# A change to a kernel

A Trainium2 kernel in raw Bass. Each change is traced through the code before it is run; then its result is given, and at the end why.

## The inputs

From the reference program:

~~~python
D_MODEL = 1024
BATCH = 1
SEQ = 512
DEPTH = 1
CTX_LEN = 256
GRID_W = 64
ROPE_THETA = 10000.0
NORM_EPS = 1e-6
Q_BLOCK = 128
A_HEADS = 4
A_HEAD_DIM = 64
A_WIDTH = A_HEADS * 2 * A_HEAD_DIM
B_HEADS = 8
B_NOPE = 64
B_ROPE = 32
B_VDIM = 64
B_Q_RANK = 256
B_KV_RANK = 128
B_WIDTH = B_HEADS * B_VDIM
MIX_WIDTH = A_WIDTH + B_WIDTH
IN_WIDTH = 3 * A_WIDTH + B_Q_RANK + B_KV_RANK + B_ROPE
SPLIT_POINTS = (A_WIDTH, 2 * A_WIDTH, 3 * A_WIDTH, 3 * A_WIDTH + B_Q_RANK,
                3 * A_WIDTH + B_Q_RANK + B_KV_RANK)
FFN_HIDDEN = -(-8 * D_MODEL // (3 * 256)) * 256
DEPTH_2 = 2
HEAD_DIM = 64
A_HEADS_2 = 8
A_KV_HEADS = 2
NB_KH_MAX = 8
NB_KW = 16
C_HEADS = 16
C_KV_HEADS = 2
C_WINDOW = 128
D_FF = 2816
CONV_W = 3
LN_EPS = 1e-5
RMS_EPS = 1e-6
NEG = -1e30
DN_ALPHA = (2 * DEPTH_2) ** 0.25
DN_BETA = (8 * DEPTH_2) ** -0.25
N_EVEN = (DEPTH_2 + 1) // 2
N_ODD = DEPTH_2 // 2
A_Q = A_HEADS_2 * HEAD_DIM
A_KV = A_KV_HEADS * HEAD_DIM
B_W = B_HEADS * HEAD_DIM
def setup_inputs(seed=0):
    out = dict(first_inputs(seed))
    for name, value in second_inputs(seed + 1).items():
        if name != "x":
            out[name + "_2"] = value
    return out
def setup_inputs(seed=0):
    import zlib
    import numpy as np
    out = dict(_drawn_inputs(seed))
    spreads = {}
    factors = {'b_ada': 4.52,
     'q_a_norm': 8.0,
     'kv_a_norm': 8.0,
     'w_q_up': 2.722,
     'diff_lambda': 4.334,
     'diff_subln': 6.333,
     'ctx_2': 5.414,
     'ada_b_2': 5.933,
     'ev_q_gain_2': 8.0,
     'ev_k_gain_2': 8.0,
     'ev_rpb_2': 8.0,
     'od_sink_2': 8.0,
     'ffn_conv_b_2': 8.0}
    for name, (base, spread) in spreads.items():
        noise = np.random.default_rng([zlib.crc32(name.encode()), seed]).standard_normal(out[name].shape)
        drawn = base * np.exp(spread * noise) if base else spread * noise
        out[name] = __import__('jax').numpy.asarray(drawn.astype(out[name].dtype))
    for name, factor in factors.items():
        out[name] = (out[name] * factor).astype(out[name].dtype)
    return out
~~~

## The kernel

This version passes the check below. Parts that the changes do not touch are left out, as marked.

~~~python
import math
from contextlib import ExitStack
import numpy as np
import concourse.bass as bass
from concourse import mybir
F32 = mybir.dt.float32
F32R = mybir.dt.float32r
ALU = mybir.AluOpType
ACT = mybir.ActivationFunctionType
AX = mybir.AxisListType
P = 128
D = 1024
# ... lines 13 to 18 left out
LAT, CTX, ALL = (2, 3, 4, 5), (0, 1), (0, 1, 2, 3, 4, 5)
# ... lines 20 to 42 left out
    def up(self, key=0):
        self.n += self.unit
        self.at[key] = self.n
        return self.sem, self.unit
# ... lines 47 to 51 left out
    def wait_ge(self, sem, value):
        if value > self.had.get(sem.name, 0):
            self.had[sem.name] = value
            self.e.wait_ge(sem, value)
class Count:
    def wait_ge(self, *a, **k):
        return self
# ... lines 59 to 87 left out
class Kit:
    def __init__(self, nc, t, out, ctx):
# ... lines 90 to 94 left out
        self.X = sb("X", 6144)
# ... lines 96 to 113 left out
        self.PS = ctx.enter_context(nc.psum_tensor("PS", [P, 8, 512], F32))
        self.att, self.split_att, self.ff = [], [], []
# ... lines 116 to 160 left out
        self.pe_score = sig("pe_score")
        self.pe_pt = sig("pe_pt")
        self.pe_side = sig("pe_side")
        self.pe_inv = sig("pe_inv")
        self.pe_out = sig("pe_out")
# ... lines 166 to 188 left out
        self.dv_max = sig("dv_max")
        self.dv_p = sig("dv_p")
        self.dv_ptc = sig("dv_ptc")
# ... lines 192 to 217 left out
        self.ac_exp = sig("ac_exp")
        self.ac_ptc = sig("ac_ptc")
        self.ac_sink = sig("ac_sink")
        self.ac_inv = sig("ac_inv")
        self.ac_out = sig("ac_out")
# ... lines 223 to 242 left out
        self.bank = {}
# ... lines 244 to 246 left out
    def rows(self, name):
# ... lines 248 to 255 left out
    def ps(self, key):
        return self.PS[:, self.bank.get(key, 0), :]
# ... lines 258 to 280 left out
    def residue(self, L, i):
        return self.att[L]["HT"][:, i * 1024:(i + 1) * 1024]
# ... lines 283 to 297 left out
    def attended(self, L, it):
        x = slice(it["col"] * P, (it["col"] + 1) * P)
# ... lines 300 to 316 left out
    def p_place(self, L, p, j):
        o = p % 2 * 1536 + j * 768
        return self.att[L]["HT"][:, o:o + 768]
    def pt_place(self, L, p, j):
        o = 3072 + p % 2 * 1536 + j * 768
        return self.att[L]["HT"][:, o:o + 768]
# ... lines 323 to 406 left out
    def g_made(self, L, j, v):
        return [self.dv_g(([x[:2] for x in ADA].index((L, j)), v, 1))]
    def gate(self, v, j):
        o = (2 * v + (j == 5)) * 1024
        return self.G[:, o:o + 1024]
    def ln_gain(self, stage, L):
        return self.LOW if stage == "a" else self.att[2]["HT"][:, 4096:6144] if L == 1 else self.ff[L]["LG"]
    def window(self, nk):
# ... lines 415 to 425 stand in the diff
            return self.X[:, o:o + 768]
        return self.att[0]["HT"][:, n % 6 * 768:(n % 6 + 1) * 768]
# ... lines 428 to 436 stand in the diff
        return [x(key) for x in (self.pe_end, self.dv_end, self.ac_end, self.pl_end)]
ADA = ([(0, 1, True), (0, 2, False), (0, 3, False), (0, 4, False), (0, 5, False)] + [(1, j, True) for j in range(6)]
       + [(2, 0, True), (2, 1, True)] + [(2, j, False) for j in range(2, 6)])
ADA_LOAD = (1, 2, 3, 10)
FEATURES = tuple((f, x) for f in range(4) for x in ((LAT, CTX) if f % 2 == 0 else (CTX, LAT)))
PROJ = [
    [("k", 512, 512, ALL), ("b", 1792, 160, CTX), ("b", 1536, 416, LAT), ("q", 0, 512, LAT), ("v", 1024, 512, ALL)],
    [("kva", 512, 256, ALL), ("qa", 0, 512, ALL), ("kb", 1280, 512, FEATURES), ("qb", 768, 512, FEATURES), ("vb", 1792, 512, ALL)],
# ... lines 445 to 498 left out
def sync_program(k, e, w):
    t = k.t
    free = [[] for _ in range(6)]
    ada_free = [[], []]
    count = [0]
    def load(L, slot, key, src, a, b):
        for s in free[slot]:
# ... lines 506 to 525 left out
    def project(L):
        for pi, (kind, c0, n, tts) in enumerate(PROJ[L]):
            for h in range(2):
# ... lines 529 to 531 left out
                free[h] = [k.dv_plo((L, pi, h, 1))]
        for slot in range(2, 6):
            free[slot] = [k.pe_proj((L, UNITS[L][-1][0]))]
    def w_out(L, n):
        for h in range(2):
            load(L, h, ("wo", L, n), wk(t[W_OUT[L]], 4 * h, 4, 512 * n, 512), 4, 512)
            free[h] = [k.dv_wolo((L, n, h, 1))]
    def ffn(L, bg):
        def fetch(pi):
# ... lines 541 to 545 left out
            free[pi % 2] = [k.dv_wlo((L, pi, 1))]
# ... lines 547 to 552 left out
    def neighbourhood(h):
        if h >= 4:
            w.wait_ge(*k.dv_max((1, last_biased(h - 4), h % 2)))
# ... lines 556 to 558 left out
    def first(h):
        kind, c0, n, _ = PROJ[0][0]
        load(0, h, (0, 0), wk(t[W_IN[0]], 4 * h, 4, c0, n), 4, n)
        free[h] = [k.dv_plo((0, 0, h, 1))]
    free[1] = [k.pe_shift("first")]
# ... lines 564 to 570 left out
    for g in range(2):
        load(0, 2 + 2 * g, ("qup", g), wk(t["w_q_up"], 0, 2, 384 * g, 384), 2, 384)
        free[2 + 2 * g] = [k.pe_proj(("qup", g, 5))]
        load(0, 3 + 2 * g, ("kvup", g), wk(t["w_kv_up"], 0, 1, 512 * g, 512), 1, 512)
        free[3 + 2 * g] = [k.pe_proj(("kvup", g, 5))]
# ... lines 576 to 595 left out
def tensor_program(k, e, w):
    PS, ident, ones = k.PS, k.ident, k.ones
    rot = {"set": list(range(8)), "n": 0}
    freed = [[] for _ in range(8)]
# ... lines 600 to 602 left out
        k.bank[key] = b
        return b
    def bank_free(b):
        for s in freed[b]:
# ... lines 607 to 611 left out
    def ada(first, last):
        rows = []
        for i in range(first, last):
            layer, j, _ = ADA[i]
            ada_columns(rows)
# ... lines 617 to 619 left out
            for v in vecs(i):
                if j not in (2, 5):
                    b, a = take(("ada rows", i, v)), k.ACC[:, v * 1024:(v + 1) * 1024]
# ... lines 623 to 626 left out
                    freed[b] = [k.dv_ada_rows((i, v))]
                    rows.append((i, v, layer, j))
            yield
            for v in vecs(i):
                if j in (2, 5):
                    a = k.ACC[:, v * 1024:(v + 1) * 1024]
                    w.wait_ge(*k.dv_ada((i, 7, v)))
                    for h in range(2):
# ... lines 635 to 637 left out
                        freed[b] = [k.dv_g((i, v, h))]
            yield
        ada_columns(rows)
        yield
    def ada_columns(rows):
        for i, v, layer, j in rows:
# ... lines 644 to 648 left out
            freed[b] = [k.dv_mod((layer, v, j))]
        rows.clear()
# ... lines 651 to 653 left out
    def turn_x(L, vec, tts, cs=range(8)):
        w.wait_ge(*k.con_in())
        for c in cs:
# ... lines 657 to 661 left out
            freed[b] = [k.dv_ht((L, vec, c)) if c % 2 else k.ac_ht((L, vec, c))]
    def turn_ahead(L):
        vec, tts = (1, CTX) if L == 1 else (0, LAT)
        for c in range(8):
# ... lines 666 to 674 left out
            freed[b] = [k.ac_ht((L, vec, c))]
# ... lines 676 to 687 left out
    def turn(L, u, kind, tt):
        base = scratch(L, u)
        if kind == "b":
            if tt >= 2:
# ... lines 692 to 696 left out
                freed[b] = [k.dv_turned(("cq", u))]
# ... lines 698 to 700 left out
            freed[b] = [k.dv_turned((L, u))]
# ... lines 702 to 707 left out
        freed[b] = [k.dv_turned((L, u)) if turned_by_dve(L, u) else k.ac_turned((L, u))]
# ... lines 709 to 712 left out
    def features(L, pi, h, out, f, tts, wh, wl):
        hh, hl = k.ht(L)
        x, t, vec = slice(f * P, (f + 1) * P), slice(tts[0] * P, (tts[-1] + 1) * P), int(tts[0] < 2)
# ... lines 716 to 724 left out
    def project(L):
# ... lines 726 to 728 left out
        for pi, (kind, c0, n, tts) in enumerate(PROJ[L]):
            parts = [[x.rearrange("p (a b) -> p a b", a=4) for x in k.weights(L, h, n)] for h in range(2)]
            pairs = unit_pairs(L, pi)
            for pair in pairs:
                if kind in ("kb", "qb"):
                    bs = [take(("proj", L, x[0])) for x in pair]
                    for h in range(2):
                        for b, (u, _, _, (f, tts)) in zip(bs, pair):
                            m = features(L, pi, h, PS[:, b, 0:len(tts) * P], f, tts, *parts[h])
                            if h == 1:
                                m.then_inc(*k.pe_proj.up((L, u)))
                                freed[b] = bank_after(L, u, kind, None)
# ... lines 741 to 755 left out
                for h in range(2):
                    wh, wl = parts[h]
                    for b, (u, _, _, tt) in zip(bs, pair):
                        s = slice(tt * P, (tt + 1) * P)
# ... lines 760 to 767 left out
                        if h == 1:
                            m.then_inc(*k.pe_proj.up((L, u)))
                            freed[b] = bank_after(L, u, kind, tt)
                            if u == pair[0][0] and kind == "qa":
                                turn_late(L, late[1:])
                    if h == 0:
# ... lines 774 to 778 left out
                        if pair in values[2:]:
                            first_heads.scores(1)
                if pair in values[1:2]:
                    keys_ready(0)
                    first_heads.scores(0)
# ... lines 784 to 798 left out
    class Att:
        def __init__(self, name, n_pt):
            self.name, self.n_pt, self.n, self.outs = name, n_pt, 0, 0
            for b in range(6):
                for s in freed[b]:
                    w.wait_ge(*s)
            self.item = {}
        def score(self, mm):
            n = self.n
            S = k.scores(self.name, n)
            self.n += 1
            if n >= 2:
                w.wait_ge(*k.ac_exp((self.name, n - 2)))
            for c, width, l, r in mm:
                m = e.matmul(S[:, c:c + width], l, r, start=True, stop=True)
            m.then_inc(*k.pe_score.up((self.name, n)))
        def turn(self, i, at, ready):
            T = PS[:, 4:6, :].rearrange("p b n -> p (b n)")
            Pt = k.att[0]["HT"][:, at * 768:(at + 1) * 768]
            for h, a in enumerate((0, 4)):
                w.wait_ge(*ready)
                prior = self.item.get(("turned", h))
                if prior is not None:
                    w.wait_ge(*(k.dv_ptc((self.name, prior)) if h else k.ac_ptc((self.name, prior))))
                for c in range(a, min(6, a + 4)):
                    m = e.transpose(T[:, c * P:(c + 1) * P], Pt[:, c * P:(c + 1) * P], ident)
                m.then_inc(*k.pe_pt.up((self.name, i, h)))
                self.item[("turned", h)] = i
        def out_pair(self, p, n_p, vs):
# ... lines 828 to 830 left out
            for s in freed[b]:
                w.wait_ge(*s)
            for j in range(2):
                w.wait_ge(*k.ac_ptc((self.name, 2 * p + j)))
                w.wait_ge(*k.dv_ptc((self.name, 2 * p + j)))
            for c in range(6):
                for j in range(2):
                    o = (n_p + (2 * p + j) % self.n_pt) * 768 + c * P
                    m = e.matmul(PS[64 * j:64 * j + 64, b, 0:P], vs[j](c), k.att[0]["HT"][:, o:o + P],
                                 start=c == 0, stop=c == 5)
            m.then_inc(*k.pe_out.up((self.name, p)))
            freed[b] = [k.ac_out((self.name, p))]
        def close(self):
            for b in range(4):
                freed[b] = [k.ac_exp((self.name, self.n - 1))]
            freed[4] = [k.ac_ptc((self.name, self.item[("turned", 0)]))]
            freed[5] = [k.dv_ptc((self.name, self.item[("turned", 1)]))]
    class PairAtt:
        def __init__(self, name, L, n_p, n_pt):
            self.name, self.n_p, self.n_pt, self.HT = name, n_p, n_pt, k.att[L]["HT"]
# ... lines 851 to 894 stand in the diff
        N = len(items)
        def free(b):
            for s in freed[b]:
                w.wait_ge(*s)
        def score(p):
            it = items[p]
            big = it["nk"] > 512
            for b in range(it["bank"], it["bank"] + (3 if big else 2)):
                free(b)
            for j, c, n, q, kt in it["mm"]:
                if big and j == 1 and c < it["nk"] - 512:
                    w.wait_ge(*k.pe_side((L, p)))
                m = e.matmul(k.pair_scores(it, j)[:, c:c + n], q, kt, start=True, stop=True)
                if big and j == 0 and c >= 512:
                    m.then_inc(*k.pe_side.up((L, p)))
            m.then_inc(*k.pe_score.up((L, p)))
            if big:
                for b in range(3):
                    freed[b] = [k.ac_exp((L, p, 0)), k.ac_exp((L, p, 1))]
            else:
                for j in range(2):
                    freed[it["bank"] + j] = [k.ac_exp((L, p, j))]
        def turn(p, u):
            unit = turned_units(items[p])[u]
            for r in range(2):
                free(5 + r)
            for i, (j, o) in enumerate(unit):
                w.wait_ge(*k.ac_exp((L, p, j)))
                for r in range(2):
                    q = slice(64 * r, 64 * r + 64)
                    m = e.transpose(PS[:, 5 + r, 64 * i:64 * i + 64], k.p_place(L, p, j)[q, o:o + P], ident[q, q])
            m.then_inc(*k.pe_pt.up((L, p, u)))
            freed[5], freed[6] = [k.ac_ptc((L, p, u))], [k.dv_ptc((L, p, u))]
        def inverse(p):
            free(7)
# ... lines 930 to 935 left out
        def result(p):
# ... lines 937 to 940 left out
            for c in range(n):
                w.wait_ge(*k.ac_ptc((L, p, c // 4)))
                w.wait_ge(*k.dv_ptc((L, p, c // 4)))
# ... lines 944 to 946 left out
            m.then_inc(*k.pe_out.up((L, p)))
            freed[7] = [k.dv_out((L, p))]
# ... lines 949 to 958 left out
    def pairs(a, items, bg):
        flat = [(p, j) for p in range(len(items)) for j in range(2)]
        def late_turn(n):
            a.turn(n, n % 5, k.dv_p((a.name, n)))
# ... lines 963 to 977 left out
    def w_out(L, bg):
        for x in (k.dv_end, k.ac_end, k.pl_end):
            w.wait_ge(*x(("att", L)))
        for i, n in out_order(L):
# ... lines 982 to 984 left out
            for c in range(8):
                wh, wl = k.out_weights(L, n, c // 4)
                x = slice(c * P, (c + 1) * P)
# ... lines 988 to 994 left out
            freed[b] = [k.dv_yg(("wo", L, tt, n))]
# ... lines 996 to 999 left out
    def turn_mid(L, f, cs, banks):
        for c in cs:
            if c < banks:
                b = take(("fx", L, f, c))
            else:
                b = k.bank[("fx", L, f, c)] = k.bank[("fx", L, f, c - banks)]
                for s in freed[b]:
# ... lines 1007 to 1011 left out
            freed[b] = [k.dv_y(("fx", L, f, c)) if c % 2 else k.ac_y(("fx", L, f, c))]
    def ffn(L, bg):
# ... lines 1014 to 1019 left out
        def up_freed(pi, gi):
            bs = [k.bank["up", L, pi, gi, j] for j in range(2)]
            if L == 0:
                freed[bs[0]], freed[bs[1]] = [k.ac_y((L, pi, gi))], [k.dv_y((L, pi, gi))]
            else:
                freed[bs[0]], freed[bs[1]] = [k.dv_y((L, pi, gi, 0))], [k.dv_y((L, pi, gi, 1))]
        def first_up(wh, wl):
# ... lines 1027 to 1030 left out
            if L != 1:
                bs = [take(("up", L, 0, 0, j)) for j in range(2)]
                for f in range(2):
                    if f:
                        turn_mid(L, 1, range(8), 6)
                    for c in range(8):
                        for j in range(2):
                            m = piece(f, bs[j], slice(256 * f, 256 * f + 256), j, c)
# ... lines 1039 to 1043 left out
            for c in range(8):
                m = piece(0, b, slice(0, 512), 0, c)
            m.then_inc(*k.pe_up.up((L, 0, 0, 0)))
            b = take(("up", L, 0, 0, 1))
            for c in range(8):
                if c == 4:
                    turn_mid(L, 1, range(4), 4)
                m = piece(0, b, slice(0, 512), 1, c)
# ... lines 1052 to 1055 left out
            for c in range(8):
                for j in range(2):
                    m = piece(1, bs[j], slice(0, 256), j, c)
# ... lines 1059 to 1061 left out
        def up(pi, gi, wh, wl):
            T = len(groups[gi][1]) * P
            for j in range(2):
                b = take(("up", L, pi, gi, j))
                out = PS[:, b, 0:T] if L == 1 else PS[:, b, :].rearrange("p (f t) -> p f t", f=2)
                for c in range(8):
                    w.wait_ge(*k.dv_wlo((L, pi, c // 4)))
                    m = three(out, wh, wl, j, c, k.fed_group(L, "HH", gi, c), k.fed_group(L, "HL", gi, c))
                m.then_inc(*k.pe_up.up((L, pi, gi, j)))
            up_freed(pi, gi)
        def down(pi, gi, tt, b, c, units, us):
# ... lines 1073 to 1075 left out
            s = slice((tt - groups[gi][1][0]) * P, (tt - groups[gi][1][0] + 1) * P)
# ... lines 1077 to 1086 left out
        for pi, q in enumerate(plan):
# ... lines 1088 to 1100 left out
            if g < len(chunks) - 1:
# ... lines 1102 to 1109 left out
                for gi, (vec, tts) in enumerate(groups):
                    for tt in tts:
# ... lines 1112 to 1114 left out
                        if c + n == len(us):
                            m.then_inc(*k.pe_down.up((L, g, h, tt)))
                            freed[bs[tt]] = [k.dv_yg((L, g, h, tt))]
                        elif (gi, tt) == (len(groups) - 1, tts[-1]):
                            m.then_inc(*k.pe_down.up((L, pi)))
            elif h == 1:
# ... lines 1121 to 1125 left out
                for gi, (vec, tts) in enumerate(groups):
                    for tt in tts:
                        for hh in range(2):
# ... lines 1129 to 1133 left out
                            freed[b] = [k.dv_x((L, g, hh, tt)) if L == 2 else k.dv_yg((L, g, hh, tt))]
            step(bg, ffn_steps(L, pi))
        step(bg, 100)
    def rows(j):
# ... lines 1138 to 1147 left out
    def columns(j):
        bs = [take(("shift", j, h)) for h in range(2)]
        w.wait_ge(*k.con_in())
        for c in range(8):
            w.wait_ge(*(k.dv_row(j) if c >= 4 else k.ac_row(j)))
            r = slice(64, 66) if c >= 4 else slice(0, 2)
# ... lines 1154 to 1160 left out
        freed[row_banks[j][0]], freed[row_banks[j][1]] = [k.ac_row(j)], [k.dv_row(j)]
# ... lines 1162 to 1188 left out
    e.drain().then_inc(*k.pe_end.up("A"))
    rot["set"], rot["n"] = list(range(8)), 0
    CQT, CKVT, _ = k.latents()
# ... lines 1192 to 1200 left out
        freed[b] = [k.dv_turned(("up", n)) if n % 2 else k.ac_turned(("up", n))]
# ... lines 1202 to 1207 left out
        freed[b] = [k.ac_cat(tt)]
# ... lines 1209 to 1223 left out
        freed[b] = [k.ac_plain(("up", n))]
# ... lines 1225 to 1237 left out
    for g in range(2):
        QB, KB, VB = b_views(k, g)
# ... lines 1240 to 1324 left out
def big_pair(q, keys):
    def cut(pieces, a, b):
        out, at = [], 0
        for kt in pieces:
            lo, hi = max(a, at), min(b, at + kt.shape[1])
            if lo < hi:
                out.append((lo, hi - lo, kt[:, lo - at:hi - at]))
            at += kt.shape[1]
        return out
    nk = sum(x.shape[1] for x in keys[0])
    first = cut(keys[0], 512, nk) + cut(keys[0], 0, 512)
    second = cut(keys[1], nk - 512, nk) + cut(keys[1], 0, nk - 512)
    return [(j, c, n, q[j], kt) for pieces in zip(first, second) for j, (c, n, kt) in enumerate(pieces)]
def small_pair(q, keys):
    out, at = [], 0
    for pieces in zip(*keys):
# ... lines 1341 to 1343 left out
def layer1_items(k):
    QA, KA, VA = k.reg(1, 0, 3072, 4), k.reg(1, 3072, 3840), k.reg(1, 3840, 4608, 6)
    QB, KB, VB = k.reg(1, 4608, 7680, 4), k.reg(1, 7680, 10752, 4), k.reg(1, 10752, 13824, 6)
# ... lines 1347 to 1351 left out
    def wide_qk(hp, tt):
        rows = [slice(64 * s, 64 * s + 64) for s in range(2)]
        return [QA[r, hp, tt * P:(tt + 1) * P] for r in rows], [KA[r, :] for r in rows]
    def near_qk(hp, tt):
        rows = [slice(64 * s, 64 * s + 64) for s in range(2)]
# ... lines 1357 to 1391 left out
def layer2_items(k):
    QA, KA, VA = k.reg(2, 0, 4096, 8), k.reg(2, 4096, 4864), k.reg(2, 4864, 5632, 6)
    out = []
    for hp in range(8):
        for tt in (3, 2, 4, 5):
# ... lines 1397 to 1399 left out
            rows = [slice(64 * s, 64 * s + 64) for s in range(2)]
# ... lines 1401 to 1418 left out
def layer0_items(k):
    out = []
    for g in range(2):
        QB, KB, VB = b_views(k, g)
        for hp in range(2):
            for tt in LAT:
                hs = (2 * hp, 2 * hp + 1)
                mm = []
                for h in hs:
                    q, kt = QB[:, h, (tt - 2) * P:(tt - 1) * P], KB[:, h, :]
# ... lines 1429 to 1473 left out
def vector_program(k, e, w):
    PS, X = k.PS, k.X
    def ada(first, last):
        rows = []
        for i in range(first, last):
# ... lines 1479 to 1496 left out
            for v in vecs(i):
                if j not in (2, 5):
                    w.wait_ge(*k.pe_ada_rows((i, v)))
                    e.tensor_copy(k.ACC[:, v * 1024:v * 1024 + 256], k.ps(("ada rows", i, v))[:, 0:256]).then_inc(*k.dv_ada_rows.up((i, v)))
# ... lines 1501 to 1626 left out
        ps, base = k.ps(("proj", L, u)), scratch(L, u) if has_turn(L, u) else 0
# ... lines 1628 to 1729 left out
    def largest(name, n, nk):
        e.tensor_reduce(k.small("att", n), k.scores(name, n)[:, 0:nk], AX.X, ALU.max, negate=True).then_inc(*k.dv_max.up((name, n)))
    def first_maxima(i):
        w.wait_ge(*k.pe_score(("A", i)))
# ... lines 1734 to 1737 left out
    def total_inverse(name, n):
        w.wait_ge(*k.ac_exp((name, n)))
        e.reciprocal(k.small("att", n, 2), k.small("att", n, 1)).then_inc(*k.dv_rstd.up((name, n)))
    def normal(name, L, n, nk, n_p):
# ... lines 1742 to 1744 left out
        e.tensor_scalar(p, p, k.small("att", n, 2), None, ALU.mult).then_inc(*k.dv_p.up((name, n)))
    def mix(i):
        ta, r2, rho = k.small("att", 2 * i, 1), k.small("att", 2 * i + 1, 2), k.small("att", 2 * i + 1, 3)
        pa, pb = k.a_place(2 * i), k.a_place(2 * i + 1)
        w.wait_ge(*k.ac_exp(("A", 2 * i + 1)))
        both = k.small("att", 2 * i, 0, 8).rearrange("p (n j) -> p n j", n=2)
        e.reciprocal(both[:, :, 2], both[:, :, 1]).then_inc(*k.dv_rstd.up(("A", i)))
        w.wait_ge(*k.dv_rstd(("A", i)))
        e.tensor_scalar(rho, r2, ta, k.NLT[:, 0:1], ALU.mult, ALU.mult).then_inc(*k.dv_rstd.up(("A", i, "rho")))
        w.wait_ge(*k.dv_rstd(("A", i, "rho")))
        e.scalar_tensor_tensor(out=pa, in0=pb, scalar=rho, in1=pa, op0=ALU.mult, op1=ALU.add).then_inc(*k.dv_p.up(("A", i)))
    def pt_tail(name, L, n, nkt, n_p, n_pt):
# ... lines 1757 to 1759 left out
        w.wait_ge(*k.pe_pt((name, n, 1)))
        if n >= n_pt:
            w.wait_ge(*k.pe_out((name, (n - n_pt) // 2)))
        e.tensor_copy(k.att[L]["HT"][:, o + 512:o + nkt * P], PS[:, k.turned_banks(name) + 1, 0:nkt * P - 512]).then_inc(*k.dv_ptc.up((name, n)))
# ... lines 1764 to 1769 left out
    def pairs(name, L, bg):
        items = items_of(k, L)
        n = 0
        for p, it in enumerate(items):
            for j in range(2):
                if n >= 3:
                    pt_tail(name, L, n - 3, items[(n - 3) // 2]["nkt"], 5, 3)
                w.wait_ge(*k.pe_score((name, n)))
# ... lines 1778 to 1787 left out
    def woven_pairs(L):
        items = items_of(k, L)
        N = len(items)
        def largest_of(p, j):
            it = items[p]
            S, low = k.pair_scores(it, j), k.pair(p, "low", j, it["nq"], 2)
            w.wait_ge(*k.pe_score((L, p)))
# ... lines 1795 to 1806 left out
            m.then_inc(*k.dv_max.up((L, p, j)))
        def inverse(p):
            n = 2 * items[p]["nq"]
            for j in range(2):
                w.wait_ge(*k.ac_exp((L, p, j)))
# ... lines 1812 to 1814 left out
        def result(p):
            it = items[p]
            w.wait_ge(*k.pe_out((L, p)))
# ... lines 1818 to 1820 left out
        def turned_p(p, u):
            it = items[p]
            if u > last_turned(it):
                return
            w.wait_ge(*k.pe_pt((L, p, u)))
            if p >= 2:
                w.wait_ge(*k.pe_out((L, p - 2)))
            e.tensor_copy(*half_turned(k, L, p, it, u, 1)).then_inc(*k.dv_ptc.up((L, p, u)))
# ... lines 1829 to 1858 left out
    def rms(key, tt, ready, gain=None, src=None):
# ... lines 1860 to 1991 left out
    def ffn(L, bg):
# ... lines 1993 to 2020 left out
        def after(tt):
            g = len(chunks) - 1
            ready = [x_added(k, L, g, h, tt) for h in range(2)]
            if L == 0:
                rms(("fin", tt), tt, ready + [k.lg_in[0](("f", 0))], F["LG"][:, 0:1024])
            elif tt in LAT:
                layer_norm("f", L, tt, ready)
# ... lines 2028 to 2063 left out
        def last_scaled(tt):
# ... lines 2065 to 2068 left out
            for h in range(2):
                s = slice(h * 512, h * 512 + 512)
# ... lines 2071 to 2087 left out
                    ps = [k.ps(("up", L, pi, gi, j)) for j in range(2)]
# ... lines 2089 to 2174 left out
    LT, lt, lam4 = k.reg(0, 0, 128), k.small("lam", 0, 0, 2), k.rows("lam").rearrange("p (a c b) -> p a c b", a=2, c=2)
# ... lines 2176 to 2180 left out
    for j in range(2):
# ... lines 2182 to 2184 left out
        for v in (1, 0):
            for h in range(2):
                x = slice(4 * h, 4 * h + 4)
                m = e.scalar_tensor_tensor(out=k.mod(0, v, j)[:, x], in0=k.ps(("shift", j, h))[:, v + 8 * h:8 * h + 8:2], scalar=float(j),
                                           in1=k.cols("ba", 8 * j, 8)[:, x], op0=ALU.add, op1=ALU.add)
            m.then_inc(*k.dv_mod.up((0, v, j)))
        if j == 0:
            split(0, 0, 0)
    w.wait_ge(*k.ac_lam())
    e.tensor_tensor(k.NLT[:, 0:1], lt[:, 1:2], lt[:, 0:1], ALU.subtract).then_inc(*k.dv_lam.up("diff"))
    w.wait_ge(*k.dv_lam("diff"))
    e.tensor_scalar(k.NLT[:, 0:1], k.NLT[:, 0:1], -LAM_INIT, None, ALU.add).then_inc(*k.dv_lam.up("neg"))
    e.tensor_scalar(k.NLT[:, 1:2], k.cols("sub"), 1.0 - LAM_INIT, None, ALU.mult).then_inc(*k.dv_lam.up("sub"))
# ... lines 2198 to 2216 stand in the diff
        w.wait_ge(*k.ac_sq(("cat", i)))
        e.tensor_reduce(ss[:, 4 * i:4 * i + 4], heads(k.att[0]["HT"][:, 512 * i:512 * i + 512], 4), AX.X,
                        ALU.add).then_inc(*k.dv_sum.up(("cat", i)))
    def cat_scaled(i):
        cat = heads(k.x(LAT[i])[:, 0:512], 4)
        w.wait_ge(*k.dv_rstd("cat"))
        e.tensor_tensor(cat, cat, bc_in(sr[:, 4 * i:4 * i + 4], 128), ALU.mult).then_inc(*k.dv_sub.up(("cat", LAT[i])))
    def turned_up(n):
        g, i, _ = up_unit(n)
        QB, KB, VB = b_views(k, g)
# ... lines 2227 to 2231 left out
            e.tensor_scalar(QB[:, :, i * P:(i + 1) * P], src, S_B, None, ALU.mult).then_inc(*k.dv_turned.up(("up", n)))
        else:
            e.tensor_copy(KB[:, :, (i - 4) * P:(i - 3) * P], src).then_inc(*k.dv_turned.up(("up", n)))
    w.wait_ge(*k.pe_end("A"))
# ... lines 2236 to 2238 left out
        ps = heads(k.ps(("proj", "up", n))[:, 0:384 if i < 4 else 512], 4)
# ... lines 2240 to 2248 left out
            e.tensor_copy(ov[:, :, 0:64], ps[:, :, 0:64]).then_inc(*k.dv_bank.up(("up", n)))
# ... lines 2250 to 2261 left out
    pairs("B", 0, bg)
# ... lines 2263 to 2284 left out
def scalar_program(k, e, w):
    t, PS, X = k.t, k.PS, k.X
    def copy(dst, src, scale=None):
        if scale is None:
            return e.activation(dst, src, ACT.Copy)
        return e.activation(dst, src, ACT.Copy, scale=scale)
# ... lines 2291 to 2293 left out
    def rms(key, tt, square, ready, src=None):
        for s in ready:
            w.wait_ge(*s)
        e.activation(square, k.x(tt) if src is None else src, ACT.Square, accum_out=k.small("rms", tt, 0)).then_inc(*k.ac_sq.up(key))
# ... lines 2298 to 2310 left out
    def turned_high(L, vec, c):
# ... lines 2312 to 2314 left out
        copy(k.ht(L)[0][:, c, off:off + n], k.turn_place(L, vec, c, n)).then_inc(*k.ac_hth.up((L, vec, c)))
# ... lines 2316 to 2327 left out
    def split(L, pi, h):
# ... lines 2329 to 2334 left out
        for i, x in enumerate((slice(0, 2 * n), slice(2 * n, 4 * n))):
            copy(hi[:, x], raw[:, x]).then_inc(*k.ac_phi.up((L, pi, h, i)))
    def turned(L, u, kind, tt):
# ... lines 2338 to 2342 left out
        copy(dst, k.ps(("turn", L, u))[:, 0:nch * P].rearrange("p (c t) -> p c t", c=nch), scale).then_inc(*k.ac_turned.up((L, u)))
    def low_rank(u, name, src, dst, j):
# ... lines 2345 to 2349 left out
        copy(dst, src, r).then_inc(*k.ac_plain.up(key))
    def projected(L, u, kind, tt):
        ps, base = k.ps(("proj", L, u)), scratch(L, u) if has_turn(L, u) else 0
# ... lines 2353 to 2356 left out
        if kind == "k":
            if tt < 2:
                copy(X[:, base:base + 512], ps).then_inc(*k.ac_plain.up((L, u)))
        elif kind == "v":
            copy(value_view(k, L, kind)[:, tt, :], ps).then_inc(*k.ac_plain.up((L, u)))
        elif kind == "b":
# ... lines 2363 to 2366 left out
            if tt < 2:
                copy(k.latents()[2][:, tt, :], ps[:, 128:160]).then_inc(*k.ac_plain.up((L, u)))
        elif kind == "qa" or kind == "kva" and L == 1:
            n, width = (8, 512) if kind == "qa" else (2, 128)
            e.activation(X[:, base + 2 * width:base + 3 * width], ps[:, 0:width], ACT.Square).then_inc(*k.ac_sq.up((L, u)))
            root((L, u), k.small("head", u, 8, n))
            if kind == "kva":
                w.wait_ge(*k.dv_bank((L, u)))
                copy(value_view(k, L, kind)[:, tt, :], ps[:, 128:256]).then_inc(*k.ac_plain.up((L, u)))
        elif kind == "kva":
            if tt < 2:
                copy(X[:, base:base + 128], ps[:, 0:128])
            else:
                w.wait_ge(*k.dv_rope((L, u)))
            copy(value_view(k, L, kind)[:, tt, :], ps[:, 128:256]).then_inc(*k.ac_plain.up((L, u)))
        elif kind in ("kb", "qb") and u % 2 == 0:
            dst = feature_view(k, kind, *tt)
            copy(dst, ps[:, 0:dst.shape[1]], 0.125 if kind == "qb" else None).then_inc(*k.ac_plain.up((L, u)))
        elif kind == "vb" and u % 2 == 0:
            copy(value_view(k, L, kind)[:, tt, :], ps).then_inc(*k.ac_plain.up((L, u)))
    def last_sums(tt):
        rms(("fin", tt), tt, k.ff[0]["LG"][:, 1024:2048], [x_added(k, 0, len(CHUNKS[0]) - 1, h, tt) for h in range(2)])
    def project(L):
# ... lines 2390 to 2408 left out
        for pi in range(len(PROJ[L])):
            pairs = unit_pairs(L, pi)
            for pair in pairs:
# ... lines 2412 to 2429 left out
                if pair == unit_pairs(0, 4)[1]:
                    w.wait_ge(*k.pe_turn((0, last_turn(0))))
                    w.wait_ge(*k.pl_kr((0, 11)))
                    for n in range(4):
                        power("A", 0, n, 768, n)
                late = pair
            if pi + 1 < len(PROJ[L]) and not any(split_early(L, x) for x in pairs[-1]):
                split(L, pi + 1, 1)
        for x in late:
            if has_turn(L, x[0]):
                turned(L, x[0], *x[2:])
    def power(name, L, n, nk, at, sign=1.0):
        w.wait_ge(*k.dv_max((name, n)))
        dst = k.a_place(n) if name == "A" else k.att[L]["HT"][:, at * 768:at * 768 + nk]
        e.activation(dst, k.scores(name, n)[:, 0:nk], ACT.Exp, bias=k.small("att", n),
                     scale=sign, accum_out=k.small("att", n, 1)).then_inc(*k.ac_exp.up((name, n)))
    def out_weights_high(L, n, h, i):
        hi, _ = k.out_weights(L, n, h)
        x = slice(2 * i, 2 * i + 2)
        if L == 0:
            w.wait_ge(*k.pe_proj(("qup", 1, 5)))
        w.wait_ge(*k.ring_in[h](("wo", L, n)))
        copy(hi[:, x, :], k.ring(L, h, 4, 512)[:, x, :]).then_inc(*k.ac_wohi.up((L, n, h, i)))
    def pairs():
        items = items_of(k, 0)
        def pt_head(n):
            o = (5 + n % 3) * 768
            w.wait_ge(*k.pe_pt(("B", n, 0)))
            if n >= 3:
                w.wait_ge(*k.pe_out(("B", (n - 3) // 2)))
            copy(k.att[0]["HT"][:, o:o + 512], PS[:, 4, 0:512]).then_inc(*k.ac_ptc.up(("B", n)))
        def result(p):
            it = items[p]
            w.wait_ge(*k.pe_out(("B", p)))
            copy(k.x(it["tt"])[:, it["col"] * P:(it["col"] + 1) * P], k.result("B", p)).then_inc(*k.ac_out.up(("B", p)))
        for p, it in enumerate(items):
            for j in range(2):
# ... lines 2467 to 2469 left out
                if n >= 5:
                    w.wait_ge(*k.pe_pt(("B", n - 5, 1)))
                power("B", 0, n, it["nk"], n % 5)
# ... lines 2473 to 2481 left out
    def woven_pairs(L):
        items = items_of(k, L)
        N = len(items)
        def turned_p(p, u):
            it = items[p]
            if u > last_turned(it):
                return
            w.wait_ge(*k.pe_pt((L, p, u)))
            if p >= 2:
                w.wait_ge(*k.pe_out((L, p - 2)))
            copy(*half_turned(k, L, p, it, u, 0)).then_inc(*k.ac_ptc.up((L, p, u)))
        def inverse(p):
            n = items[p]["nq"] * P
            w.wait_ge(*k.pe_inv((L, p)))
            w.wait_ge(*k.pe_out((L, p)))
            if p >= 2:
                w.wait_ge(*k.dv_out((L, p - 2)))
            copy(k.inverses(p)[:, 0:n], PS[:, 7, 256:256 + n]).then_inc(*k.ac_inv.up((L, p)))
        def powers(p, j):
            it = items[p]
            nk, nq = it["nk"], it["nq"]
            S, to, n = k.pair_scores(it, j), k.p_place(L, p, j), nk // nq
            w.wait_ge(*k.dv_max((L, p, 1 if nk > 512 else j)))
            if p >= 2:
                w.wait_ge(*k.pe_pt((L, p - 2, last_turned(items[p - 2]))))
            for t in range(nq):
                m = e.activation(to[:, t * n:(t + 1) * n], S[:, t * n:(t + 1) * n], ACT.Exp, bias=k.pair(p, "low", 2 * t + j),
                                 scale=-1.0 if it["bias"] or "sink" in it else 1.0, accum_out=k.pair(p, "sum", 2 * t + j))
            m.then_inc(*k.ac_exp.up((L, p, j)))
# ... lines 2511 to 2513 left out
        for i in range(N + 2):
            if i >= 2:
                turned_p(i - 2, 1)
# ... lines 2517 to 2519 left out
            if 1 <= i <= N:
                turned_p(i - 1, 0)
# ... lines 2522 to 2527 left out
    def turn_mid(L, f):
# ... lines 2529 to 2536 left out
        def high(c):
            w.wait_ge(*(k.dv_y(("fx", L, f, c)) if c % 2 else k.ac_y(("fx", L, f, c))))
            copy(k.fed(L, "HH", f, c), k.fed_work(L, f, c)).then_inc(*k.ac_hi.up(("fx", L, f, c)))
# ... lines 2540 to 2554 left out
    def split_up(L, pi):
# ... lines 2556 to 2565 left out
        for i, x in enumerate((slice(0, half), slice(half, a * b))):
            if gated(L, pi):
                w.wait_ge(*k.dv_wg((pi, i)))
            copy(hi[:, x], raw[:, x]).then_inc(*k.ac_whi.up((L, pi, i)))
    def w_out(L):
# ... lines 2571 to 2577 left out
        def high(i):
# ... lines 2579 to 2582 left out
            for h in range(2):
                x = slice(h * 512, h * 512 + 512)
                copy(xh[:, x], k.x(tt)[:, x]).then_inc(*k.ac_xh.up((L, tt, h)))
# ... lines 2586 to 2605 left out
    def ffn(L):
# ... lines 2607 to 2623 left out
        for pi, q in enumerate(plan):
# ... lines 2625 to 2629 left out
            if q[0] == "up":
                i = ups.index(pi)
                us = chunks[q[1]]
                for gi, (vec, tts) in enumerate(groups):
# ... lines 2634 to 2638 left out
                        ps = k.ps(("up", L, pi, gi, j))[:, 0:T]
# ... lines 2640 to 2658 left out
                    copy(k.acts(L, us)[gi][0][:, q[2] - us[0], :], z).then_inc(*k.ac_hi.up((L, pi, gi)))
# ... lines 2660 to 2681 left out
    e.dma_start(k.ROWS[:, :], t["rows"].to_broadcast([P, NROW])).then_inc(*k.row_in.up())
    w.wait_ge(*k.col_in())
    e.activation(k.CS[:, :], k.cols("c", 0, 32), ACT.Silu).then_inc(*k.ac_cs.up())
    for tt in ALL:
        o = 1024 * (1 + tt % 2)
        rms(("x", tt), tt, k.reg(0, o, o + 1024), [k.x_in[tt]()])
    lt = k.small("lam", 0, 0, 2)
    w.wait_ge(*k.dv_lam("sum"))
    e.activation(lt, lt, ACT.Exp).then_inc(*k.ac_lam.up())
    for j in range(2):
        w.wait_ge(*k.pe_shift((j, 0)))
        copy(k.ACC[0:2, j * 1024:j * 1024 + 512], k.ps(("row", j, 0))[0:2, :]).then_inc(*k.ac_row.up(j))
# ... lines 2694 to 2722 stand in the diff
        w.wait_ge(*k.ac_out(("A", 12 + i)))
        e.activation(k.att[0]["HT"][:, 512 * i:512 * i + 512], k.x(tt)[:, 0:512], ACT.Square).then_inc(*k.ac_sq.up(("cat", i)))
    def turned_up(n):
        g, i, _ = up_unit(n)
        QB, KB, VB = b_views(k, g)
        if n % 2:
            return
        w.wait_ge(*k.pe_turn(("up", n)))
        src = k.ps(("turn", "up", n))[0:96, :].rearrange("p (c t) -> p c t", c=4)
        if i < 4:
            copy(QB[:, :, i * P:(i + 1) * P], src, S_B).then_inc(*k.ac_turned.up(("up", n)))
        else:
            copy(KB[:, :, (i - 4) * P:(i - 3) * P], src).then_inc(*k.ac_turned.up(("up", n)))
    w.wait_ge(*k.pe_end("A"))
    for n in range(20):
        g, i, tt = up_unit(n)
        _, _, VB = b_views(k, g)
        o = n % 3 * 640
        ps = heads(k.ps(("proj", "up", n))[:, 0:384 if i < 4 else 512], 4)
        if n % 10:
            turned_up(n - 1)
        if i < 4:
            w.wait_ge(*k.dv_rope(("up", n)))
            copy(heads(X[:, o:o + 384], 4)[:, :, 0:64], ps[:, :, 0:64]).then_inc(*k.ac_plain.up(("up", n)))
        else:
            w.wait_ge(*k.dv_bank(("up", n)))
            copy(heads(VB[:, tt, :], 4), ps[:, :, 64:128]).then_inc(*k.ac_plain.up(("up", n)))
# ... lines 2750 to 2753 left out
        if n == CAT_TURNED:
            for x in LAT:
                w.wait_ge(*k.pe_turn(("cat", x)))
                w.wait_ge(*k.dv_lam("sub"))
                copy(k.x(x)[:, 0:512], k.ps(("cat", x)), k.NLT[:, 1:2]).then_inc(*k.ac_cat.up(x))
# ... lines 2759 to 2777 left out
def gpsimd_program(k, e, w):
    t, X = k.t, k.X
    def gate_bias(layer, j, v, ready):
        b = t["b_ada"] if layer == 0 else t[f"b_ada{layer}"]
        for s in ready:
# ... lines 2783 to 2825 left out
    def windows():
        w.wait_ge(*k.con_in())
        w.wait_ge(*k.row_in())
        for nk, parts in ((640, {0: None, 256: "mlo", 384: None, 512: "mhi"}), (512, {0: None, 384: "mhi"})):
            at = sorted(parts) + [nk]
            for a, b in zip(at, at[1:]):
# ... lines 2832 to 2835 left out
        e.tensor_scalar(k.sinks(), k.rows("sink"), -1.0, None, ALU.mult).then_inc(*k.pl_table.up("window"))
    def sink_less(p):
        for j in range(2):
            w.wait_ge(*k.dv_max((2, p, j)))
# ... lines 2840 to 2842 left out
    def sink_added(p):
        w.wait_ge(*k.ac_sink(p))
        for j in range(2):
            w.wait_ge(*k.ac_exp((2, p, j)))
# ... lines 2847 to 2889 left out
    def ffn(L):
# ... lines 2891 to 2919 left out
        def output(tt):
            rows, last = slice((tt - 2) * P, (tt - 1) * P), tt == LAT[-1]
            if last:
                w.wait_ge(*k.dv_ln((("f", 2, tt), 0)))
                e.dma_start(k.out[rows, 0:512], k.x(tt)[:, 0:512]).then_inc(*k.out_st[4].up())
            w.wait_ge(*k.dv_ln((("f", 2, tt), 1)))
            s = slice(512 if last else 0, 1024)
            e.dma_start(k.out[rows, s], k.x(tt)[:, s]).then_inc(*k.out_st[tt - 2].up())
# ... lines 2928 to 2958 left out
    w.wait_ge(*k.pe_pt(("A", 0, 1)))
# ... lines 2960 to 2969 left out
            e.tensor_copy(ov[:, :, 64:96], bc_mid(KR[:, i - 4, :], 4)).then_inc(*k.pl_kr.up(("up", n)))
# ... lines 2971 to 3072 left out
    for n, (tile, pieces) in enumerate(((0, (0, 128)), (1, (256, 64, 128)), (3, (256, 384)))):
# ... lines 3074 to 3085 left out
def kernel(**inputs):
# ... lines 3087 to 3097 left out
    rows = np.concatenate([a["diff_lambda"].reshape(-1), a["ev_q_gain_2"][0], a["ev_k_gain_2"][0], a["od_sink_2"][0]])
# ... lines 3099 to 3127 left out
~~~

## The check

Each version is built for the chip and then run in the instruction-level simulator with its race detector on. The run must end, and the outputs must be finite and agree with the reference within bounds. A version can fail by a data race, a semaphore race, a deadlock, NaN or inf, wrong values, a read of memory that it has not written, or a refusal by the build. The simulator fills memory that was never written with NaN and refuses most reads of bytes that still belong to an earlier tile.

## Change 1, to the kernel above

~~~diff
--- before.py
+++ after.py
@@ -415,11 +415,12 @@
         return self.reg(2, 11264, 11904) if nk == 640 else self.reg(2, 11904, 12416)
     def sinks(self):
         return self.reg(2, 12416, 12432)
-    def ring_bank(self, n):
-        return 2 * (n % 3)
     def scores(self, name, n):
-        b = 2 * (n % 2) if name == "B" else self.ring_bank(n)
-        return self.PS[:, b:b + 2, :].rearrange("p b n -> p (b n)")
+        if name == "B":
+            b = 2 * (n % 2)
+            return self.PS[:, b:b + 2, :].rearrange("p b n -> p (b n)")
+        b, o = 3 * (n // 2 % 2), n % 2 * 768
+        return self.PS[:, b:b + 3, :].rearrange("p b n -> p (b n)")[:, o:o + 768]
     def a_place(self, n):
         if n < 4:
             o = (0, 768, 4096, 4864)[n]
@@ -428,9 +429,7 @@
     def turned_banks(self, name):
         return 4 if name == "B" else 6
     def result(self, name, q):
-        return self.ps(("out", name, q))[:, 0:P] if name == "B" else self.PS[:, self.result_bank(name, q), 384:512]
-    def result_bank(self, name, q):
-        return self.ring_bank(2 * q + 2 if name == "A" else 2 * q) + 1
+        return self.ps(("out", name, q))[:, 0:P] if name == "B" else self.PS[:, 7, 384:512]
     def ada_landed(self, i, c):
         return (self.row_block_in if i in ADA_LOAD else self.ada_in)[c % 2]((i, c))
     def ends(self, key):
@@ -851,44 +850,42 @@
         def free(self, b):
             for s in freed[b]:
                 w.wait_ge(*s)
-        def score_pair(self, p, mms):
-            for n in (2 * p, 2 * p + 1):
-                self.free(k.ring_bank(n))
-                self.free(k.ring_bank(n) + 1)
-            S = [k.scores(self.name, n) for n in (2 * p, 2 * p + 1)]
-            for pieces in zip(*mms):
-                for j, (c, width, l, r) in enumerate(pieces):
-                    m = e.matmul(S[j][:, c:c + width], l, r, start=True, stop=True)
-            m.then_inc(*k.pe_score.up((self.name, p)))
-            for n in (2 * p, 2 * p + 1):
-                for b in range(2):
-                    freed[k.ring_bank(n) + b] = [k.ac_exp((self.name, n))]
         def scores(self, i):
             QT, KT = k.reg(0, 0, 2048, 4), k.reg(0, 2048, 5120, 4)
-            h, c = i // 4, i % 4 * P
-            self.score_pair(i, [full_mm(QT[64 * s:64 * s + 64, h, c:c + P], KT[64 * s:64 * s + 64, h, :]) for s in range(2)])
+            h, c, b = i // 4, i % 4 * P, 3 * (i % 2)
+            rows = [slice(64 * s, 64 * s + 64) for s in range(2)]
+            for x in range(3):
+                self.free(b + x)
+            for j, o, n, q, kt in big_pair([QT[r, h, c:c + P] for r in rows], [[KT[r, h, :]] for r in rows]):
+                if (j, o) == (1, 0):
+                    w.wait_ge(*k.pe_side((self.name, i)))
+                m = e.matmul(k.scores(self.name, 2 * i + j)[:, o:o + n], q, kt, start=True, stop=True)
+                if (j, o) == (0, 512):
+                    m.then_inc(*k.pe_side.up((self.name, i)))
+            m.then_inc(*k.pe_score.up((self.name, i)))
+            for x in range(3):
+                freed[b + x] = [k.ac_exp((self.name, 2 * i + j)) for j in range(2)]
         def turn(self, i, nkt, ready):
             T = PS[:, 6:8, :].rearrange("p b n -> p (b n)")
             Pt = k.a_place(2 * i)
+            w.wait_ge(*ready)
             for h, a in enumerate(range(0, nkt, 4)):
-                w.wait_ge(*ready)
                 self.free(6 + h)
                 for c in range(a, min(nkt, a + 4)):
                     m = e.transpose(T[:, c * P:(c + 1) * P], Pt[:, c * P:(c + 1) * P], ident)
-                m.then_inc(*k.pe_pt.up((self.name, i, h)))
-                freed[6 + h] = [k.dv_ptc((self.name, i)) if h else k.ac_ptc((self.name, i))]
+                freed[6 + h] = [k.ac_ptc((self.name, i))]
+            m.then_inc(*k.pe_pt.up((self.name, i, 1)))
         def turned_p(self, i):
             o = (self.n_p + i % self.n_pt) * 768
             return self.HT[:, o:o + 768]
         def out_one(self, i, v):
-            b, pt = k.result_bank(self.name, i), self.turned_p(i)
-            self.free(b)
+            pt = self.turned_p(i)
             w.wait_ge(*k.ac_ptc((self.name, i)))
-            w.wait_ge(*k.dv_ptc((self.name, i)))
+            self.free(7)
             for c in range(6):
                 m = e.matmul(k.result(self.name, i), pt[:, c * P:(c + 1) * P], v(c), start=c == 0, stop=c == 5)
             m.then_inc(*k.pe_out.up((self.name, i)))
-            freed[b] = [k.ac_out((self.name, i))]
+            freed[7] = [k.ac_out((self.name, i))]
     def full_mm(l, kt):
         return [(0, 512, l, kt[:, 0:512]), (512, 256, l, kt[:, 512:768])]
     def woven_pairs(L, items):
@@ -2198,19 +2195,12 @@
     bg = ada(1, 4)
     w.wait_ge(*k.dv_lam("neg"))
     project(0, bg)
-    def a_tail(i):
-        w.wait_ge(*k.pe_pt(("A", i, 1)))
-        if i >= 2:
-            w.wait_ge(*k.pe_out(("A", i - 2)))
-        o = (6 + i % 2) * 768
-        e.tensor_copy(k.att[0]["HT"][:, o + 512:o + 768], PS[:, 7, 0:256]).then_inc(*k.dv_ptc.up(("A", i)))
     w.wait_ge(*k.pe_proj((0, UNITS[0][-1][0])))
-    for i in range(2, 18):
+    for i in range(2, 17):
         if i < 16:
             first_maxima(i)
-        if 3 <= i <= 16:
+        if i >= 3:
             mix(i - 1)
-        a_tail(i - 2)
     e.drain().then_inc(*k.dv_end.up("A"))
     ss, sa, sr = (k.small("sub", 0, 16 * i, 16) for i in range(3))
     def cat_sum(i):
@@ -2694,29 +2684,34 @@
         if j == 0:
             split(0, 0, 0)
     project(0)
-    def a_head(i):
+    def a_turned(i):
         o = (6 + i % 2) * 768
-        w.wait_ge(*k.pe_pt(("A", i, 0)))
+        w.wait_ge(*k.pe_pt(("A", i, 1)))
         if i >= 2:
             w.wait_ge(*k.pe_out(("A", i - 2)))
-        copy(k.att[0]["HT"][:, o:o + 512], PS[:, 6, :]).then_inc(*k.ac_ptc.up(("A", i)))
+        copy(k.att[0]["HT"][:, o:o + 768], PS[:, 6:8, :].rearrange("p b n -> p (b n)")[:, 0:768]).then_inc(*k.ac_ptc.up(("A", i)))
+    def a_power(n):
+        i = n // 2
+        if i >= 5:
+            w.wait_ge(*(k.dv_p(("A", i - 3)) if n % 2 else k.pe_pt(("A", i - 3, 1))))
+        power("A", 0, n, 768, n % 6)
     def a_result(i):
         w.wait_ge(*k.pe_out(("A", i)))
         w.wait_ge(*k.dv_rstd(("A", i)))
         copy(k.x(LAT[i % 4])[:, i // 4 * P:(i // 4 + 1) * P], k.result("A", i),
              k.small("att", 2 * i, 2)).then_inc(*k.ac_out.up(("A", i)))
     w.wait_ge(*k.pe_proj((0, UNITS[0][-1][0])))
-    for i in range(2, 16):
-        for n in (2 * i, 2 * i + 1):
-            if i >= 5:
-                w.wait_ge(*(k.dv_p(("A", i - 3)) if n % 2 else k.pe_pt(("A", i - 3, 1))))
-            power("A", 0, n, 768, n % 6)
-            if i >= 3 and n % 2 == 0:
-                a_result(i - 3)
-        a_head(i - 2)
+    for i in range(3, 16):
+        a_turned(i - 3)
+        a_power(2 * i - 2)
+        a_power(2 * i - 1)
+        a_result(i - 3)
+    a_turned(13)
+    a_power(30)
     a_result(13)
+    a_power(31)
     for i in (14, 15):
-        a_head(i)
+        a_turned(i)
         a_result(i)
     e.drain().then_inc(*k.ac_end.up("A"))
     for i, tt in enumerate(LAT):
~~~

### Trace

**Step 1. The hunks in order.**
- `scores`: `"A"` moves from two banks per head (`ring_bank`) to 768 columns inside three banks per pair, at `b = 3 * (n // 2 % 2)`, `o = n % 2 * 768`.
- `result`: `"A"` moves to bank 7, columns 384:512; `result_bank` and `ring_bank` go.
- `PairAtt.scores`: uses `big_pair`, a new `pe_side` key `("A", i)`, and frees three banks on both `ac_exp`.
- `turn`: one `pe_pt` increment, key `(..., i, 1)`; banks 6 and 7 both released by `ac_ptc`.
- `out_one`: waits `ac_ptc` and `free(7)`; the `dv_ptc` wait goes.
- VectorE: `a_tail` goes and the loop ends at 16.
- ScalarE: `a_turned` copies 768 columns from banks 6 and 7; `a_power` and the loop are reordered.

**Step 2. Score addresses.** For pair 0, head 0 takes flat columns 0:768, which is bank 0 and columns 0:256 of bank 1. Head 1 takes 768:1536, which is columns 256:512 of bank 1 and all of bank 2. Pair 1 does the same in banks 3, 4, 5, pair 2 returns to 0 to 2, and pair 15 uses 3 to 5. Bank 1 (or 4) now belongs to two heads.

**Step 3. Does any matmul cross a bank, or do two row tiles meet in the middle bank?** With `nk` = 768, `first` is (512, 256), (0, 512) and `second` is (256, 512), (0, 256). Zipped, the order is (j0, 512, 256) into bank 1 at 0:256, (j1, 256, 512) into flat 1024:1536, bank 2; (j0, 0, 512) into bank 0; (j1, 0, 256) into bank 1 at 256:512. None crosses a bank. The heads sit in rows 0 to 63 and 64 to 127, so bank 1 is written by two row tiles, which the Trainium skill's PSUM page says software must keep apart. `if (j, o) == (1, 0)` waits on `pe_side`, raised on the (0, 512) matmul itself, so completion separates them. The second `start=True` clears bits and not data, so head 0's columns survive.

**Step 4. Reuse of the score banks by TensorE.** `scores(2)` frees banks 0, 1, 2, each holding `ac_exp(("A", 0))` and `ac_exp(("A", 1))`. Each exponential waits for its own maximum, so both readers of each head are finished. `scores(15)` similarly waits for exponentials 26 and 27.

**Step 5. The two readers of one pair.** VectorE reads through `largest`: `e.tensor_reduce(k.small("att", n), k.scores(name, n)[:, 0:nk], ...)`, incrementing `dv_max.up((name, n))` per head. ScalarE reads in `power`: `w.wait_ge(*k.dv_max((name, n)))`, then the `Exp` over `k.scores(name, n)[:, 0:nk]`.

For pair 2, head 4 occupies bank 0 and part of bank 1, head 5 the rest of bank 1 and bank 2. With maxima taken in rising head order, `dv_max(("A", 4))` releases exponential 4 while VectorE starts the maximum of head 5. Exponential 4 reads bank 1 at 0:256; maximum 5 reads bank 1 at 256:512. Does anything order them?

`a_power(4)` has `i` = 2, so its guard `if i >= 5` adds no wait. For `a_power(10)`, `i` = 5, the even branch waits `pe_pt(("A", 2, 1))`, which concerns an older pair. `a_power(30)` waits `pe_pt(("A", 12, 1))`. None names maximum `n + 1`. `mix(i - 1)` waits for exponential `2i - 1` and comes after `first_maxima(i)`, so it does not hold an exponential of pair i behind that pair's second maximum.

The left-out lines of `first_maxima` could take the heads in another order; the printed lines do not show it. Pair 0's exponentials in `project` go through the same `power`.

The two accesses cover all 128 partitions. The PSUM page counts ScalarE read with VectorE read on one bank and quadrant as a collision, disjoint columns included.

**Step 6. How the kernel treats the same layout elsewhere.** In ScalarE's `woven_pairs`, a pair with `nk > 512` also shares a middle bank, and there the line is `w.wait_ge(*k.dv_max((L, p, 1 if nk > 512 else j)))`: the first exponential waits for the second head's maximum. `power` has no such clause. Before the change each `"A"` head had whole banks of its own, so `dv_max((name, n))` was enough. The suspicion stays open as a fault.

**Step 7. Banks 6 and 7.** `turn(i)` waits `free(6)` and `free(7)`, writes 6 and columns 0:256 of 7, and signals on the last transpose; TensorE completes in order, so one increment covers both banks. `a_turned` waits `pe_pt(("A", i, 1))`. `out_one` waits `ac_ptc`, then bank 7, and its six matmuls form one unbroken group, so no transpose clears its bits midway. `a_result` waits `pe_out`, and the next `turn` waits `ac_out` through `freed[7]`.

**Step 8. Could the order hang?** ScalarE runs `a_turned(0)`, powers 4 and 5, `a_result(0)`, `a_turned(1)`; in the middle `a_turned(7)`, powers 18 and 19, `a_result(7)`; at the end `a_turned(13)`, power 30, `a_result(13)`, power 31, then pairs 14 and 15. TensorE must issue `out_one(j)` before `turn(j + 1)`: otherwise `freed[7]` would hold `ac_ptc(j + 1)`, which follows `a_result(j)`. The loop calling these is left out. With scores(i), out(i-3), turn(i-2) every wait resolves: scores(i) needs exponentials 2i-4 and 2i-3, behind `a_turned(i-4)`, and turn(i-2) needs result i-3, behind powers 2i-2 and 2i-1, whose scores are already issued. No cycle is shown.

**Step 9. Removed waits and indices.** `dv_ptc` for `"A"` loses its producer and its printed consumers together. The printed GpSimd wait is `pe_pt(("A", 0, 1))`, still produced. Powers 4 to 31 are each issued once; `mix` covers 2 to 15 in this loop. The target places `(6 + i % 2) * 768` are guarded by `pe_out(i - 2)`.

**Step 10. Weighing.** Arithmetic, bank reuse and the turned path close on printed lines. What remains is the unordered ScalarE and VectorE reading of the middle bank of each pair; whether the reads overlap in time depends on how far VectorE runs ahead. The hang in step 8 depends on an unseen order and ranks lower. The forecast is a PSUM bank conflict between the exponential of an even head and the maximum of the odd head.

Verdict before the run: it fails with a data race (chance of passing: 32 in 100).

### Result

The version failed with a data race.

~~~text
PsumBankConflict: PSUM bank conflict (core 0): Activation READ(PS) and the earlier DVE READ(PS) both use PSUM bank 1, partitions 0-31, and nothing orders them: the earlier instruction is DVE instruction #162 and engine Activation is only synchronized with DVE instructions through #161.
Prior Instruction I-5390 : DVE TensorReduce out=[dt.float32@SM_set+4:[[256, 128], [1, 1]]] in=[dt.float32@PS_set+768:[[4096, 128], [1, 768]]] op=AluOpType.max axis=AxisListType.X negate=True  update:S[dv_max]++1
Current Instruction I-2026 : ACT Activation wait:S[dv_max]>=1 out=[dt.float32@X_set:[[6144, 128], [1, 768]], dt.float32@SM_set+1:[[256, 128], [1, 1]]] in=[dt.float32@PS_set:[[4096, 128], [1, 768]], dt.float32@SM_set:[[256, 128], [1, 1]], 1, 0] func=ActivationFunctionType.Exp  update:S[ac_exp]++1
~~~

## Trying a fix

Step 5 found this fault on pair 2; the message shows it on pair 0. DVE #162 is head 1's maximum at PS_set+768; the exponential of head 0 waits only `S[dv_max]>=1`, covering DVE through #161. Both read bank 1. `power` must await the pair's odd maximum.

~~~diff
--- before.py
+++ after.py
@@ -2430,5 +2430,5 @@
                 turned(L, x[0], *x[2:])
     def power(name, L, n, nk, at, sign=1.0):
-        w.wait_ge(*k.dv_max((name, n)))
+        w.wait_ge(*k.dv_max((name, n | 1 if name == "A" else n)))
         dst = k.a_place(n) if name == "A" else k.att[L]["HT"][:, at * 768:at * 768 + nk]
         e.activation(dst, k.scores(name, n)[:, 0:nk], ACT.Exp, bias=k.small("att", n),
~~~

Every exponential of "A", the four in `project` included, now follows both maxima of its pair. Both maxima rest on the same `pe_score` key, and no printed maximum waits for an exponential of its own pair, so the longer wait closes no visible cycle. "B" keeps two whole banks per head and its old wait. The risks left are the unseen TensorE call order of step 8 and the handover of banks inside `project`; they weigh less than the closed conflict. Chance of passing: 86 in 100.

The patched version passed the check.

The run confirms that the wait on the pair's odd maximum removes the conflict and that no deadlock or second fault was hidden behind it; the patched version was not run on a chip. The patch cures the fault and keeps the three-bank layout. The wait on the odd head covers both maxima only where VectorE takes the odd head's second; the message shows that for pair 0, and for the other pairs it rests on left-out lines of `first_maxima` and on the pass. It gives up only the overlap of an even head's exponential with the odd head's maximum, the overlap that was the fault. No other printed place needs mending.

## Why change 1 failed

The deciding rule is on the Trainium skill's PSUM page: two engines may not touch one bank and quadrant at once, two reads and disjoint columns included. Before the change, `return 2 * (n % 3)` put the two heads of a pair in different banks, so a wait per head was enough. The page gives such overlaps, measured on trn2, as errors with mostly wrong read data, so a chip is exposed too; whether these two reads would overlap in time there is not shown.

The trace in hindsight. Step 5 decided it: it found the shared bank and showed that no printed wait names maximum `n + 1`. Step 6 strengthened it with the woven code's `1 if nk > 512 else j`.

Step 5 left the order of maxima to unseen lines in `first_maxima`; the message settles it for pair 0. Step 8 rested on a left-out loop. The patched version, which changes only the wait in `power`, passed, so no deadlock of that kind arose there.

To carry over. When a PSUM layout is packed so that two heads share a bank and quadrant, check that any two accesses to it by different engines are ordered one way or the other, reads and disjoint columns included. A signal for the head taken first does not order the accesses to the head taken second.
